# A change to a kernel

A Trainium2 kernel in raw Bass. Each change is traced through the code before it is run; then its result is given, and at the end why.

## The inputs

From the reference program:

~~~python
D_MODEL = 1024
BATCH = 1
SEQ = 512
DEPTH = 1
N_HEADS = 8
HEAD_DIM = 64
ATTN_WIDTH = N_HEADS * HEAD_DIM
KV_RANK = 128
IDX_HEADS = 8
IDX_DIM = 64
TOPK_MAX = 256
Q_BLOCK = 128
CHUNK = 128
GMLP_GROUPS = 4
GMLP_GROUP_DIM = 128
GMLP_WIDTH = GMLP_GROUPS * GMLP_GROUP_DIM
NUM_BUCKETS = 32
MAX_DISTANCE = 128
N_GROUPS = 4
EXPERTS_PER_GROUP = 8
N_EXPERTS = N_GROUPS * EXPERTS_PER_GROUP
TOP_K_INNER = 2
D_FF_EXPERT = 256
EPS = 1e-6
IN_SIZES = (ATTN_WIDTH, KV_RANK, IDX_HEADS * IDX_DIM, IDX_DIM, IDX_HEADS, GMLP_WIDTH, GMLP_WIDTH, D_MODEL, D_MODEL)
IN_COLS = ATTN_WIDTH + KV_RANK + IDX_HEADS * IDX_DIM + IDX_DIM + IDX_HEADS + 2 * GMLP_WIDTH + 2 * D_MODEL
DEPTH_2 = 2
N_HEADS_2 = 16
ATTN_WIDTH_2 = N_HEADS_2 * HEAD_DIM
DILATED_PATTERNS = ((128, 1), (512, 4), (2048, 16))
N_GROUPS_2 = len(DILATED_PATTERNS)
FOX_Q_BLOCK = 128
ROT_DIM = HEAD_DIM // 4
ROPE_THETA = 500000.0
D_FF = -(-8 * D_MODEL // (3 * 256)) * 256
RMS_EPS = 1e-6
NEG_INF = -1e30
def setup_inputs(seed=0):
    out = dict(first_inputs(seed))
    for name, value in second_inputs(seed + 1).items():
        if name != "x":
            out[name + "_2"] = value
    return out
def setup_inputs(seed=0):
    import zlib
    import numpy as np
    out = dict(_drawn_inputs(seed))
    spreads = {}
    factors = {'kv_norm_g': 4.367,
     'ln_v_g': 8.0,
     'ln_v_b': 5.228,
     'b_spatial': 8.0,
     'norm1_g': 3.17,
     'router_expert_b': 2.69,
     'final_norm_g': 4.301,
     'a_norm_2': 8.0,
     'b_norm_2': 6.675,
     'final_norm_2': 7.146,
     'ffn_norm_2': 5.805}
    for name, (base, spread) in spreads.items():
        noise = np.random.default_rng([zlib.crc32(name.encode()), seed]).standard_normal(out[name].shape)
        drawn = base * np.exp(spread * noise) if base else spread * noise
        out[name] = __import__('jax').numpy.asarray(drawn.astype(out[name].dtype))
    for name, factor in factors.items():
        out[name] = (out[name] * factor).astype(out[name].dtype)
    return out
~~~

## The kernel

This version passes the check below. Parts that the changes do not touch are left out, as marked.

~~~python
import concourse.bass as bass
from concourse import mybir
from contextlib import ExitStack
F32 = mybir.dt.float32
F32R = mybir.dt.float32r
I32 = mybir.dt.int32
ALU = mybir.AluOpType
ACT = mybir.ActivationFunctionType
AXX = mybir.AxisListType.X
P = 128
T = 512
NT = T // P
D = 1024
KD = D // P
# ... lines 15 to 17 left out
NE = 32
NG = 4
EPG = NE // NG
FE = 256
# ... lines 22 to 29 left out
R = 64
SLOTS = 50
TRIPS = SLOTS // 2 - 1
# ... lines 33 to 60 left out
def two_blocks_kernel(nc, a):
# ... lines 62 to 176 left out
    both = at("both", AR + 26.75, [P, NT, NE], F32R)
# ... lines 178 to 188 left out
    w_first = at("w_first", AR + 32, [P, 3, 2048])
    w_ring = [at("w_ring0", AR + 56, [P, 3, 2048]), at("w_ring1", AR, [P, 3, 2048])]
    up_high = at("up_high", 45, [P, 2, KD, 2 * FE], F32R)
    up_low = at("up_low", 77, [P, 2, KD, 2 * FE], F32R)
    xg = at("xg", 29, [R, 2, D])
    xt = at("xt", AR + 24, [P, 2, KD, 2 * R], F32R)
    lower = at("lower", AR + 81, [R, 2 * FE])
    gated = at("gated", AR + 83, [R, 2 * FE])
    sg = at("sg", AR + 85, [R, FE])
    he = at("he", AR + 86, [R, FE])
    het = at("het", AR + 87, [P, 2, R])
    y_out = at("y_out", AR + 88, [R, 2, D])
# ... lines 201 to 240 left out
    bank = [ctx.enter_context(nc.psum_tensor(f"bank{i}", [P, 512], F32)) for i in range(8)]
    G = bank[0:4]
# ... lines 243 to 324 left out
    rt_out = sem("rt_out")
# ... lines 326 to 329 left out
    m_part = sem("m_part")
    rt_slots = sem("rt_slots")
    m_first = sem("m_first")
    m_gate3 = sem("m_gate3")
    m_up3 = sem("m_up3")
    m_dn3 = sem("m_dn3")
    m_high = sem("m_high")
    m_low = sem("m_low")
# ... lines 338 to 349 left out
    m_scat0 = sem("m_scat0")
    m_scat1 = sem("m_scat1")
# ... lines 352 to 358 left out
    m_down = sem("m_down")
    m_y = sem("m_y")
# ... lines 361 to 408 left out
    m_up = [[m_up00, m_up01], [m_up10, m_up11]]
# ... lines 410 to 413 left out
    def index_queries(h):
        return (qi_first if h < 4 else qi_last)[:, h % 4, :], slice(DH * (h % 2), DH * (h % 2) + DH)
# ... lines 416 to 445 left out
    AO_FILL += [("last", 0, 0), ("tile", 1), ("last", 1, 0), ("last", 0, 1), ("tile", 2), ("last", 1, 1),
                ("last", 0, 2), ("tile", 3), ("last", 1, 2), ("last", 0, 3), ("last", 1, 3)]
# ... lines 448 to 458 left out
    def ffn_part(r, half, i):
        part = 1 - i if r == 2 and half else i
        return 4 * part, min(4, FF_ROUNDS[r] - 4 * part)
# ... lines 462 to 466 left out
    def _(sp):
        def load(n, slot, pieces):
            if not isinstance(n, int) or n >= 2:
# ... lines 470 to 535 left out
        def slot_of(j):
            return sp.value_load(slot_expert[0:1, bass.ds(j, 1)] if not isinstance(j, int)
                                 else slot_expert[0:1, j:j + 1], min_val=0, max_val=NE - 1)
        def gate(ring, e, done):
            sp.dma_start(ring[:, 0, :].rearrange("p (k n) -> p k n", k=KD), expert("w_gate", e)).then_inc(done, 16)
        def up(ring, e, done):
            sp.dma_start(ring[:, 1, :].rearrange("p (k n) -> p k n", k=KD), expert("w_up", e)).then_inc(done, 16)
        def down(ring, e, done):
            sp.dma_start(ring[:, 2, :].rearrange("p (k n) -> p k n", k=2), expert("w_down", e)).then_inc(done, 16)
# ... lines 545 to 551 left out
        gate(w_first, 0, m_first)
        up(w_first, 0, m_first)
        down(w_first, 0, m_first)
        gate(w_ring[0], 1, m_up[0][0])
        up(w_ring[0], 1, m_up[0][1])
        load_wide(B_DIL, a["a_w_in_2"][0], 0, 3 * D * GROUP_ORDER[0])
        for t in range(NT):
            sp.wait_ge(nm_rows, NT + t + 1)
            sp.dma_start(d_rows[t * P:(t + 1) * P, :], xn[:, t, :]).then_inc(rows_stored, 16)
            if t == 1:
                sp.wait_ge(wo_out, 8)
                gate(w_ring[1], 2, m_up[1][0])
                up(w_ring[1], 2, m_up[1][1])
                down(w_ring[1], 2, m_dn[1])
        sp.wait_ge(rt_out, NT)
        down(w_ring[0], 1, m_dn[0])
        sp.wait_ge(m_low, 1)
        gate(w_first, 3, m_gate3)
        sp.wait_ge(m_low, 2)
        up(w_first, 3, m_up3)
        sp.wait_ge(m_low, 3)
        gate(w_ring[0], 4, m_up[0][0])
        sp.wait_ge(m_low, 4)
        up(w_ring[0], 4, m_up[0][1])
        def next_up(j, b):
            e = slot_of(j)
            sp.wait_ge(m_low, 2 * j - 3)
            gate(w_ring[b], e, m_up[b][0])
            sp.wait_ge(m_low, 2 * j - 2)
            up(w_ring[b], e, m_up[b][1])
        def next_down(j, b):
            e = slot_of(j)
            sp.wait_ge(m_down, j - 1)
            down(w_ring[b], e, m_dn[b])
        sp.wait_ge(rt_tables, 1)
        n_less = sp.value_load(trips[0:1, 1:2], min_val=NE // 2 - 1, max_val=TRIPS - 1)
        n_less2 = sp.value_load(trips[0:1, 2:3], min_val=NE // 2 - 2, max_val=TRIPS - 2)
        sp.wait_ge(m_down, 1)
        down(w_first, 3, m_dn3)
        sp.wait_ge(m_low, 5)
        gate(w_ring[1], 5, m_up[1][0])
        sp.wait_ge(m_low, 6)
        up(w_ring[1], 5, m_up[1][1])
        sp.wait_ge(m_down, 2)
        down(w_ring[0], 4, m_dn[0])
        next_up(6, 0)
        sp.wait_ge(m_low, 8)
        sp.dma_start(gw1[:, :], a["final_norm_g"].partition_broadcast(P)).then_inc(gains_loaded, 16)
        with sp.Fori(3, n_less) as i:
# ... lines 601 to 604 left out
        next_down(2 * n_less2 + 1, 1)
        next_up(2 * n_less2 + 3, 1)
        next_down(2 * n_less2 + 2, 0)
        next_down(2 * n_less2 + 3, 1)
# ... lines 609 to 718 left out
    def _(pe):
# ... lines 720 to 777 left out
        def by_rows(n, mov_k, act, k0, kn, outs, free, done, start, stop, order=0):
            block_ready(n)
            wh, wl = weights(n % 2, mov_k)
            for t in range(NT):
                if start and free is not None:
# ... lines 783 to 797 left out
        def tall(n, j0, before=None):
            block_ready(n)
            wh, wl = weights(n % 2, 8)
            for m in range(2):
# ... lines 802 to 804 left out
                for k in range(KD):
                    c = slice(m * P, (m + 1) * P)
# ... lines 807 to 847 left out
        def index_scores(unit):
# ... lines 849 to 852 left out
            out, cols, k = SB[unit % 2], slice(qt * P, (qt + 1) * P), (qt + 1) * P
# ... lines 854 to 856 left out
        for i in range(4):
            n, c = B_U + i // 2, slice(i % 2 * P, i % 2 * P + P)
# ... lines 859 to 869 left out
        with pe.Fori(0, 2) as it:
            for c in range(2):
# ... lines 872 to 874 left out
                for m in range(2):
                    j = 20 + 2 * c + m
                    pe.wait_ge(in_evac, 4 * it + j - 7)
                    for k in range(KD):
                        cc = slice(m * P, (m + 1) * P)
# ... lines 880 to 901 left out
        def attend(base, tile0, q_, k_, v_, sc_, pt_, mask, steps, each, heads=HH, turns=0):
            deep = 2
            units = NT * heads
            def scores(u):
# ... lines 906 to 908 left out
                for i in range(2):
                    rows = slice(DH * i, DH * i + DH)
# ... lines 911 to 954 left out
        def late_gate(i, k):
# ... lines 956 to 963 left out
            cc = slice((i % 2) * P, (i % 2 + 1) * P)
# ... lines 965 to 968 left out
        def picked(qt, h):
            if h == 0:
                pe.wait_ge(ix_masked, qt + 1)
            return slice(0, (qt + 1) * P), idx_r[:, qt, 0:(qt + 1) * P]
# ... lines 973 to 976 left out
        for b in range(4):
# ... lines 978 to 981 left out
            for m in range(4):
# ... lines 983 to 986 left out
                for k in range(4):
                    cc = slice(m * P, (m + 1) * P)
# ... lines 989 to 1013 left out
        for i in range(2 * NT + 2):
            if i >= 2:
# ... lines 1016 to 1020 left out
                if half:
                    last.then_inc(rt_out, 1)
# ... lines 1023 to 1049 left out
        def rows_come(b, uses):
            pe.wait_ge(m_gath[b], 16 * uses)
# ... lines 1052 to 1055 left out
        def turn_he():
            for c in range(2):
                last = pe.transpose(SB[0][:, c * R:(c + 1) * R], he[:, c:FE:2], ident[0:R, 0:R])
            last.then_inc(m_he_turned, 1)
        def up(j, b, before):
            pe.wait_ge(m_xt, j + 1)
            if isinstance(j, int) and j == 0:
                pe.wait_ge(m_part, 8)
            else:
                pe.wait_ge(m_high, 2 * j)
            for k in range(KD):
                if k == KD - 1 and before is not None:
                    pe.wait_ge(m_he, before + 1)
                pe.matmul(G[b][:, :], xt[:, b, k, :], up_high[:, b, k, :], start=(k == 0), stop=False)
            if before is not None:
                turn_he()
            pe.wait_ge(m_low, 2 * j + 2)
            for k in range(KD):
                last = pe.matmul(G[b][:, :], xt[:, b, k, :], up_low[:, b, k, :], start=False, stop=(k == KD - 1))
            last.then_inc(m_gu, 1)
        def down(j, ring, loaded, count, come=None):
            pe.wait_ge(m_het, j + 1)
            pe.wait_ge(loaded, count)
            w = ring[:, 2, :].rearrange("p (k n) -> p k n", k=2)
            pe.wait_ge(m_y, j + 1)
# ... lines 1081 to 1086 left out
            last.then_inc(m_down, 1)
        n_less = pe.value_load(trips[0:1, 1:2], min_val=NE // 2 - 1, max_val=TRIPS - 1)
# ... lines 1089 to 1095 left out
        down(0, w_first, m_first, 48, lambda: rows_come(1, 2))
        turn_rows(3, 1)
        up(2, 0, 1)
        down(1, w_ring[0], m_dn[0], 16, lambda: rows_come(0, 3))
        turn_rows(4, 0)
        up(3, 1, 2)
        down(2, w_ring[1], m_dn[1], 16, lambda: rows_come(1, 3))
        turn_rows(5, 1)
        up(4, 0, 3)
        down(3, w_first, m_dn3, 16, lambda: rows_come(0, 4))
        turn_rows(6, 0)
        up(5, 1, 4)
        down(4, w_ring[0], m_dn[0], 32, lambda: rows_come(1, 4))
        with pe.Fori(2, n_less) as i:
            turn_rows(2 * i + 3, 1)
            up(2 * i + 2, 0, 2 * i + 1)
            down(2 * i + 1, w_ring[1], m_dn[1], 16 * i, lambda: rows_come(0, i + 3))
            turn_rows(2 * i + 4, 0)
            up(2 * i + 3, 1, 2 * i + 2)
            down(2 * i + 2, w_ring[0], m_dn[0], 16 * i + 16, lambda: rows_come(1, i + 3))
        pe.wait_ge(m_he, 2 * n_less + 2)
        pe.matmul(SB[1][0:R, 0:R], ident[:, 0:R], ident[:, 0:R], start=True, stop=True)
        turn_he()
        down(2 * n_less + 1, w_ring[1], m_dn[1], 16 * n_less)
# ... lines 1120 to 1217 left out
        for v in range(6):
# ... lines 1219 to 1222 left out
            def scores(u):
                if u >= 2:
                    pe.wait_ge(at_read, unit0 - 32 + u)
                for i in range(4):
                    for w in (u, u + 1):
# ... lines 1228 to 1231 left out
                        rows = slice(DH * (h % 2), DH * (h % 2) + DH)
# ... lines 1233 to 1305 left out
        def swiglu(l):
            for r, chunks in enumerate(FF_ROUNDS):
# ... lines 1308 to 1310 left out
                def first_block(k):
# ... lines 1312 to 1321 left out
                    for m in range(2):
                        cc = slice(m * P, (m + 1) * P)
# ... lines 1324 to 1327 left out
                def up(i, peeled):
                    for c in range(1 if peeled else 0, 2):
# ... lines 1330 to 1333 left out
                        for m in range(2):
                            cc = slice(m * P, (m + 1) * P)
# ... lines 1336 to 1362 left out
        def first_fox(k):
# ... lines 1364 to 1366 left out
            for m in range(2):
                cc = slice(m * P, (m + 1) * P)
# ... lines 1369 to 1377 left out
        def project_fox(r, i, k):
# ... lines 1379 to 1385 left out
            if kind < 2:
                cc = slice(m * P, (m + 1) * P)
# ... lines 1388 to 1406 left out
        def diagonal(qt, h):
            return slice(qt * P, (qt + 1) * P), causal_r[:, :]
# ... lines 1409 to 1453 left out
    def _(act):
# ... lines 1455 to 1459 left out
        def split_high(n, slot, uses):
            act.wait_ge(raw_loaded[slot], 32 * uses)
            act.activation(w_high[:, slot, :], raw[:, slot, :], ACT.Copy).then_inc(high_done, 1)
# ... lines 1463 to 1484 left out
        def turned_high(dst, scale=None):
# ... lines 1486 to 1488 left out
            kw = {} if scale is None else {"scale": scale}
            act.activation(dst, TB[m % 2][:, :], ACT.Copy, **kw).then_inc(turn_high, 1)
        def turned_norm(g, n):
            for c in range(KD):
                turned_high(h_high[:, c, :], gcol[:, g, c:c + 1])
                if 1 <= c <= 4:
                    if c == 1:
                        act.wait_ge(raw_loaded[n % 2], 32 * (n // 2 + 1))
                    cols = slice(512 * (c - 1), 512 * c)
                    last = act.activation(w_high[:, n % 2, cols], raw[:, n % 2, cols], ACT.Copy)
# ... lines 1499 to 1506 left out
        for c in range(KD):
            if c < 4:
                cols = slice(512 * c, 512 * c + 512)
                act.activation(w_high[:, 0, cols], raw[:, 0, cols], ACT.Copy).then_inc(q_high if c < 3 else high_done, 1)
# ... lines 1511 to 1521 left out
        for i in range(2):
            for m in range(2):
                take(4 + 2 * i + m, qT[:, 2 * i + m, :], ACT.Copy, scale=-SCALE)
            ahead(B_Q + i)
        chunk[0] += 2
        for i in range(2):
            for m in range(2):
                j = 8 + 2 * i + m
                act.wait_ge(in_out, j + 1)
                for h in (4 * i + 2 * m, 4 * i + 2 * m + 1):
                    q_, rows = index_queries(h)
                    last = act.activation(q_[rows, :], G[j % 4][rows, :], ACT.Copy)
# ... lines 1534 to 1565 left out
        for m in range(4):
            act.wait_ge(kv_out, m + 1)
            act.activation(KT[:, m, :], G[m][:, :], ACT.Copy).then_inc(kv_copied, 1)
        phase_end(1)
        for t in range(NT):
            act.wait_ge(kv_out, 5 + t)
            act.activation(V[:, t, :], (SB + TB)[t][:, :], ACT.Copy).then_inc(kv_copied, 1)
        def attend(base, sc_, pt_, groups, empty, blocks, heads=HH):
            deep = 2
            def copy(u):
                k = (u // heads + 1) * P
                act.wait_ge(at_turned, base + u + 1)
                act.activation(pt_[:, u % deep, 0:k], T3[u % deep][:, 0:k], ACT.Copy).then_inc(at_copied, 1)
# ... lines 1579 to 1596 left out
        def take_gate(i):
            act.wait_ge(in_out, 28 + i + 1)
            act.activation(gates[:, 8 + i, :], G[2 + i % 2][:, :], ACT.Copy).then_inc(in_evac, 1)
        def gate_blocks(i):
            if i % 2:
                ahead(B_GATES + 4 + i // 2)
            if 2 <= i < 6:
                act.wait_ge(gm_mul, i - 1)
                act.activation(u_high[:, i - 2, :], uT[:, i - 2, :], ACT.Copy).then_inc(gm_high, 1)
# ... lines 1606 to 1612 left out
        def merged(c):
            act.wait_ge(pj_sum, c + 1)
            act.activation(merged_high[c // 4][:, c % 4, :], gates[:, c, :], ACT.Copy).then_inc(pj_high, 1)
# ... lines 1616 to 1624 left out
        def rows_ahead(n0, out, free, r, more=True, beside=None):
            root_table()
            for half in range(2):
                half_read()
                if more or half == 0:
                    ahead(n0 + 2 * half)
                if half == 0:
                    act.wait_ge(out, 4)
                    ahead(n0 + 1)
            for t in range(NT):
                norm_tile(NT * r + t, t, free, NT + t + 1)
                if beside:
                    beside(t)
            if more:
                act.wait_ge(out, 8)
                ahead(n0 + 3)
        def first_part(i):
            q, k = i // 4, 2 * (i % 4)
            if i == 0:
                act.wait_ge(wo_out, 8)
                act.wait_ge(m_first, 48)
            act.activation(up_high[:, 0, k:k + 2, FE * q:FE * q + FE],
                           w_first[:, q, 2 * k * P:2 * (k + 2) * P].rearrange("p (k n) -> p k n", k=2), ACT.Copy)\
               .then_inc(m_part, 1)
        def router_rows(t):
            for g in range(2):
                act.wait_ge(turned, chunk[0] + 1)
                act.activation(x_turn[:, 4 * g:4 * g + 4, t * P:(t + 1) * P],
                               TB[chunk[0] % 2][:, :].rearrange("p (k n) -> p k n", k=4), ACT.Copy)\
                   .then_inc(turn_free, 1)
                chunk[0] += 1
                if t:
                    first_part(2 * (t - 1) + g)
        rows_ahead(B_WOUT, wo_out, wo_free, 1, False, lambda t: router_rows(0) if t == NT - 2 else None)
        for t in range(1, NT):
            router_rows(t)
        first_part(6)
        first_part(7)
        phase_mark()
        def turned_he(j):
            act.wait_ge(m_he_turned, j + 1)
            act.activation(het[:, :, :], SB[0][:, 0:2 * R].rearrange("p (c n) -> p c n", c=2), ACT.Copy)\
               .then_inc(m_het, 1)
        def up_part(ring, b, q):
            act.activation(up_high[:, b, :, FE * q:FE * q + FE], ring[:, q, :].rearrange("p (k n) -> p k n", k=KD),
                           ACT.Copy).then_inc(m_high, 1)
        def up_next(j, b, ring, loaded, uses, q):
            act.wait_ge(loaded[q], 16 * uses)
            if q == 0 and (not isinstance(j, int) or j >= 2):
                act.wait_ge(m_gu, j - 1)
            up_part(ring, b, q)
        def rows_high(j, b):
            act.wait_ge(m_turned, j + 1)
            if not isinstance(j, int) or j >= 2:
                act.wait_ge(m_gu, j - 1)
            act.activation(xt[:, b, :, 0:R], TB[b][:, :].rearrange("p (k n) -> p k n", k=KD), ACT.Copy)\
               .then_inc(m_xt_high, 1)
        def gate(j, b):
            act.wait_ge(m_gu, j + 1)
            if not isinstance(j, int) or j >= 1:
                act.wait_ge(m_gated, 2 * j)
# ... lines 1686 to 1691 stand in the diff
        act.activation(g_exp[:, :, :], g_exp[:, :, :], ACT.Exp)
        act.activation(rv[:, 5, :], rv[:, 5, :], ACT.Exp).then_inc(rt_exp, 1)
        phase_mark()
        act.wait_ge(rt_tables, 1)
# ... lines 1696 to 1720 stand in the diff
            norm_tile(2 * NT + t, t, y_summed, t + 1)
        phase_mark()
        for c in range(KD):
            turned_high(h_high[:, c, :], gg[:, c:c + 1])
            if c == 1:
                norm_tile(2 * NT + NT - 1, NT - 1, y_summed, NT)
                split_high(B_DIL + 1, (B_DIL + 1) % 2, (B_DIL + 1) // 2 + 1)
            if 2 <= c < 2 + NT:
                second_squares(c - 2)
            if c == 6:
                half_read()
                ahead(B_DIL)
        phase_mark()
        def empty_pair(v, i):
            kind, q = divmod(i, 4)
            pair, kh = slot_parts(v, q)
            for t in (2 * pair, 2 * pair + 1) if kh else ():
                m = 12 * v + 4 * kind + t
                act.wait_ge(dl_out, m + 1)
                dst = dV[:, v % 2, t, :] if kind == 2 else qk[:, 4 * kind + t, :]
                act.activation(dst, bank_of(v, kind, t)[:, :], ACT.Copy, scale=r12[:, order_of(v), t:t + 1])\
                   .then_inc(dl_evac, 1)
        def next_block(v, i):
            kind, q = divmod(i, 4)
            pair, kh = slot_parts(v, q)
            if pair == 1:
                if kh == 0:
                    half_read()
                ahead(B_DIL + (3 * v + kind) * 2 + kh)
        ao_groups = groups_after(AO_STEPS, AO_ENDS)
        def after_group(f):
            what = AO_FILL[f]
            if what[0] == "chunk":
                act.wait_ge(ao_out, f + 1)
                act.activation(h_high[:, what[1], :], G[2 + f % 2][:, :], ACT.Copy).then_inc(ao_high, 1)
            elif what[0] == "tile":
                act.wait_ge(ao_out, f + 1)
                act.activation(h_high[:, 4:8, what[1] * P:what[1] * P + P],
                               G[2 + f % 2][:, :].rearrange("p (k n) -> p k n", k=4), ACT.Copy).then_inc(ao_high, 1)
            elif what[2] == NT - 1:
                act.wait_ge(ao_out, f + 1)
                ahead(B_AOUT + (0 if what[0] == "first" else 2) + what[1])
        act.wait_ge(row_moved, 32)
        for i in range(2, 12):
            empty_pair(0, i)
            next_block(0, i)
        unit0 = 32
        for v in range(6):
            g = group_of(v)
            chunk[0] += 8
            hu = 2 if g == 0 else 4
            w = T // hu
            per_tile = HH // hu
            units = NT * per_tile
            def copy(u):
                act.wait_ge(at_turned, unit0 + u + 1)
                act.activation(dPT[:, u % 3, :], TB[u % 2][:, :], ACT.Copy).then_inc(at_copied, 1)
            sums = msm[:, 1, 0, :] if g == 0 else dms[:, g - 1, 1, :]
            def merge_weights(t):
                act.wait_ge(mg_exp_in, NT * (v // 3) + t + 1)
# ... lines 1781 to 1828 left out
            norm_tile(NT * 4 + t, t, ao_free, AO_FILL.index(("last", 1, t)) + 1)
# ... lines 1830 to 1833 left out
        def swiglu(l):
            for r, chunks in enumerate(FF_ROUNDS):
                n0 = B_FFN[l] + FF_BLOCK[r]
                f0 = 22 * l + FF_CHUNK[r]
                with act.Fori(0, chunks // 2) as i:
                    for c in range(2):
# ... lines 1840 to 1844 left out
                        act.activation(act_high[:, bass.ds(c + 2 * i, 1), :],
                                       gu[:, c, :].rearrange("p (o n) -> p o n", o=1), ACT.Copy).then_inc(ff_high, 1)
                if r == 2:
                    if l == 0:
                        act.wait_ge(fo_loaded, 32)
                        act.activation(fw_split[:, :, 0:16], fw_raw[:, :, :], ACT.Copy).then_inc(fo_high, 1)
# ... lines 1851 to 1865 left out
        def empty_fox(r, i):
# ... lines 1867 to 1870 left out
            if kind == 0:
                act.activation(dst, G[2 + j % 2][:, :], ACT.Copy, scale=-SCALE).then_inc(fo_evac, 1)
            elif kind == 1:
                act.activation(dst, G[2 + j % 2][:, :], ACT.Copy).then_inc(fo_evac, 1)
            else:
                act.activation(dst, G[2 + j % 2][:, 0:QUAD * DH], ACT.Copy).then_inc(fo_evac, 1)
# ... lines 1877 to 1887 left out
        act.activation(lgT[:, :], SB[0][0:32, :], ACT.Copy).then_inc(fo_high, 1)
# ... lines 1889 to 1916 left out
    def _(dve):
# ... lines 1918 to 1931 left out
        def sub(out, x, y):
            return dve.tensor_tensor(out=out, in0=x, in1=y, op=ALU.subtract)
        chunk = [0]
        highs = [0]
        def turned_low(dst, high, scale=None):
# ... lines 1937 to 1940 left out
            if scale is None:
                last = sub(dst, TB[m % 2][:, :], high.bitcast(F32))
            else:
                last = dve.scalar_tensor_tensor(out=dst, in0=TB[m % 2][:, :], scalar=scale,
                                                in1=high.bitcast(F32), op0=ALU.mult, op1=ALU.subtract)
# ... lines 1946 to 1951 left out
        def norm_tile(q, t, dst, wide=None, turned=False):
            dve.wait_ge(nm_root, q + 1)
            step(dve.reciprocal(rstd[:, t:t + 1], rms[:, t:t + 1]))
            if wide is None:
# ... lines 1956 to 1966 left out
        def turned_norm(g):
            for c in range(KD):
                turned_low(h_low[:, c, :], h_high[:, c, :], None if g is None else gcol[:, g, c:c + 1])
# ... lines 1970 to 2017 left out
        for h in range(3, HH):
            bias_row(h)
            if h < HH - 1:
                c = h - 3
                dve.wait_ge(qi_high, c + 1)
                for head in (2 * c, 2 * c + 1):
                    q_, rows = index_queries(head)
                    other = slice(P - DH, P) if head % 2 == 0 else slice(0, DH)
# ... lines 2026 to 2140 left out
        def onto_x(out, free, r, wide=None):
            for half in range(2):
                for t in range(NT):
# ... lines 2144 to 2146 left out
                    if half and t:
                        norm_tile(NT * r + t - 1, t - 1, xn, wide, wide is not None)
            norm_tile(NT * r + NT - 1, NT - 1, xn, wide, wide is not None)
# ... lines 2150 to 2161 left out
        def up_part(ring, b, q):
            dve.tensor_tensor(out=up_low[:, b, :, FE * q:FE * q + FE],
                              in0=ring[:, q, :].rearrange("p (k n) -> p k n", k=KD),
                              in1=up_high[:, b, :, FE * q:FE * q + FE].bitcast(F32),
                              op=ALU.subtract).then_inc(m_low, 1)
        dve.wait_ge(m_part, 4)
        up_part(w_first, 0, 0)
        for t in range(NT):
            dve.wait_ge(rt_out, t + 1)
# ... lines 2171 to 2223 left out
                 SB[0][:, 0:NT * NE].unsqueeze(1).broadcast_to([P, 2, NT * NE])))
        step(reduce(posf[:, :], r2[:, :, :], ALU.add))
        step(dve.scalar_tensor_tensor(out=cut7[:, :, :], in0=by_pair(posf).broadcast_to([P, 2 * NT, steps_of]),
                                      scalar=1.0 / R,
                                      in1=cst[:, C_SLOT + 1:C_SLOT + T // R].unsqueeze(1)
                                      .broadcast_to([P, 2 * NT, steps_of]), op0=ALU.mult, op1=ALU.is_ge))
        step(reduce(cut[:, :], cut7[:, :, :], ALU.add))
        step(dve.scalar_tensor_tensor(out=row_of[:, :], in0=cut[:, :], scalar=float(-R), in1=posf[:, :],
                                      op0=ALU.mult, op1=ALU.add))
        dve.wait_ge(m_idx, 6)
        step(dve.tensor_tensor(out=row_hot[:, :, :],
                               in0=cst[:, C_SLOT:C_SLOT + R].unsqueeze(1).broadcast_to([P, 2 * NT, R]),
                               in1=by_pair(row_of).broadcast_to([P, 2 * NT, R]), op=ALU.is_equal))
        mul(row_hot[:, :, :], row_hot[:, :, :], by_pair(id_less).broadcast_to([P, 2 * NT, R]))
        step(add(own[:, :], own[:, :], cut[:, :]))
        dve.wait_ge(rt_counted, 3)
        ends = G[0][:, 0:NE]
        step(dve.scalar_tensor_tensor(out=starts[:, :], in0=G[0][:, NE:2 * NE], scalar=float(NE - 1), in1=slots,
                                      op0=ALU.add, op1=ALU.subtract))
        places(over, starts[:, :])
        step(dve.scalar_tensor_tensor(out=over[:, :], in0=cut[:, :], scalar=1.0, in1=over[:, :],
                                      op0=ALU.min, op1=ALU.mult))
        step(add(posf[:, :], own[:, :], over[:, :]))
        dve.tensor_tensor(out=slot_hot[:, :, :],
                          in0=cst[:, C_SLOT:C_SLOT + SLOTS].unsqueeze(1).broadcast_to([P, 2 * NT, SLOTS]),
                          in1=by_pair(posf).broadcast_to([P, 2 * NT, SLOTS]),
                          op=ALU.is_equal).then_inc(rt_ready, 1)
        step(dve.tensor_tensor(out=slotf[:, :, :], in0=ends[0:1, :].unsqueeze(1).broadcast_to([1, SLOTS - NE, NE]),
                               in1=cst[0:1, C_SLOT:C_SLOT + SLOTS - NE].unsqueeze(2).broadcast_to([1, SLOTS - NE, NE]),
                               op=ALU.is_le))
        dve.wait_ge(rt_counted, 4)
        step(dve.tensor_scalar(second[:, :], SB[0][0:R, 0:SLOTS], float(T - OOB), float(-T), ALU.is_ge, ALU.mult))
        dve.scalar_tensor_tensor(out=slot_tokens[:, :], in0=SB[0][0:R, 0:SLOTS], scalar=float(OOB), in1=second[:, :],
                                 op0=ALU.add, op1=ALU.add).then_inc(rt_slots, 1)
        dve.tensor_scalar(slot_rows[:, :], SB[0][0:R, 0:SLOTS], float(OOB), None, ALU.add).then_inc(rt_slots, 1)
        dve.tensor_copy(slote[:, 0:NE], cst[0:1, C_SLOT:C_SLOT + NE])
        step(reduce(slote[:, NE:SLOTS], slotf[:, :, :], ALU.add))
        step(dve.tensor_scalar(slot_expert[:, :], slote[:, :], float(NE - 1), None, ALU.min))
        step(dve.tensor_scalar(cnt[0:1, 0:1], ends[0:1, NE - 1:NE], float(NE), None, ALU.add))
        step(dve.tensor_scalar(slote[:, 0:TRIPS], cst[0:1, C_SLOT:C_SLOT + 2 * TRIPS:2], cnt[0:1, 0:1], None,
                               ALU.is_lt))
        step(reduce(posf[0:1, 0:1], slote[:, 0:TRIPS], ALU.add))
        step(dve.tensor_scalar(posf[0:1, 1:2], posf[0:1, 0:1], -1.0, None, ALU.add))
        step(dve.tensor_scalar(posf[0:1, 2:3], posf[0:1, 0:1], -2.0, None, ALU.add))
        dve.tensor_copy(trips[:, 0:3], posf[0:1, 0:3]).then_inc(rt_tables, 1)
        phase_mark()
        m_scat = [m_scat0, m_scat1]
        m_gath = [m_gath0, m_gath1]
        def rows(j, b):
            dve.wait_ge(m_xt_high, j + 1)
            sub(xt[:, b, :, R:2 * R], TB[b][:, :].rearrange("p (k n) -> p k n", k=KD),
                xt[:, b, :, 0:R].bitcast(F32)).then_inc(m_xt, 1)
        def inner(j, b):
            dve.wait_ge(m_lower, j + 1)
            for q in range(2):
                half = slice(FE * q, FE * q + FE)
                add(gated[:, half], lower[:, half], G[b][0:R, half]).then_inc(m_gated, 1)
            dve.wait_ge(m_silu, j + 1)
            dve.wait_ge(m_gated, 2 * j + 2)
            mul(he[:, :], sg[:, :], gated[:, FE:2 * FE]).then_inc(m_he, 1)
# ... lines 2284 to 2308 stand in the diff
        n_less = dve.value_load(trips[0:1, 1:2], min_val=NE // 2 - 1, max_val=TRIPS - 1)
        n_less2 = dve.value_load(trips[0:1, 2:3], min_val=NE // 2 - 2, max_val=TRIPS - 2)
        dve.wait_ge(rt_exp, 1)
        step(reduce(row(1), g_exp[:, :, :], ALU.add))
        step(dve.reciprocal(row(2), row(1)))
        step(dve.tensor_scalar(row(6), row(5), 1.0, None, ALU.add))
# ... lines 2315 to 2333 stand in the diff
            dve.wait_ge(m_gath[b], 16 * n_trips + 16)
            dve.tensor_copy(xg[:, b, 0:1], G[2][0:R, 0:1])
        phase_mark()
        dve.wait_ge(gains_loaded, 32)
        mul(gg[:, :], gcol[:, NORM_A, :], gcol[:, 6, :])
        for t in range(NT):
            dve.wait_ge(tile_loaded[t], 48)
            step(dve.scalar_tensor_tensor(out=X[:, t, :], in0=y_in[:, 0, t, :], scalar=gate_w[:, 0, t:t + 1],
                                          in1=X[:, t, :], op0=ALU.mult, op1=ALU.add))
            dve.scalar_tensor_tensor(out=X[:, t, :], in0=y_in[:, 1, t, :], scalar=gate_w[:, 1, t:t + 1],
                                     in1=X[:, t, :], op0=ALU.mult, op1=ALU.add).then_inc(y_summed, 1)
        phase_mark()
        dve.wait_ge(y_summed, NT)
        for c in range(KD):
            turned_low(h_low[:, c, :], h_high[:, c, :], gg[:, c:c + 1])
            if 1 <= c <= NT:
                t = c - 1
                dve.wait_ge(nm_root, 2 * NT + t + 1)
                step(dve.reciprocal(rstd[:, t:t + 1], rms[:, t:t + 1]))
                dve.scalar_tensor_tensor(out=xn[:, t, :], in0=X[:, t, :], scalar=rstd[:, t:t + 1], in1=gw1[:, :],
                                         op0=ALU.mult, op1=ALU.mult).then_inc(nm_rows, 1)
            if c == KD - 1:
                dve.wait_ge(nm_root, 4 * NT)
                step(dve.reciprocal(rstd2[:, :], rms[:, :]))
                mul(r12[:, 0, :], rstd[:, :], rstd2[:, :]).then_inc(nm_rows, NT)
        phase_mark()
        stored = [dl_stored0, dl_stored1]
        def rotate(v, kind):
            order = order_of(v)
            dve.wait_ge(dl_evac, 12 * v + 4 * (kind + 1))
            qv = qk[:, 4 * kind:4 * kind + 4, :].rearrange("p a (h d) -> p a h d", h=HH)
            x1, x2 = qv[:, :, :, 0:8], qv[:, :, :, 8:16]
            cos = cst[:, C_COS + 64 * order:C_COS + 64 * order + 32].rearrange("p (a f) -> p a f", f=8)\
                .unsqueeze(2).broadcast_to([P, 4, 8, 8])
            sin = cst[:, C_SIN + 64 * order:C_SIN + 64 * order + 32].rearrange("p (a f) -> p a f", f=8)\
                .unsqueeze(2).broadcast_to([P, 4, 8, 8])
            mul(rot[:, 0], x1, cos)
            mul(rot[:, 1], x2, sin)
            mul(rot[:, 2], x2, cos)
            step(mul(rot[:, 3], x1, sin))
            sub(x1, rot[:, 0], rot[:, 1])
            add(x2, rot[:, 2], rot[:, 3]).then_inc(dl_rot, 1)
            dve.wait_ge(dl_rot, 2 * v + kind + 1)
        ao_groups = groups_after(AO_STEPS, AO_ENDS)
        def after_group(f):
            what, g_ = AO_FILL[f], G[2 + f % 2]
            if what[0] == "chunk":
                dve.wait_ge(ao_high, what[1] + 1)
                sub(h_low[:, what[1], :], g_[:, :], h_high[:, what[1], :].bitcast(F32)).then_inc(ao_free, 1)
            elif what[0] == "tile":
                dve.wait_ge(ao_high, 4 + what[1] + 1)
                part = (slice(0, P), slice(4, 8), slice(what[1] * P, what[1] * P + P))
                sub(h_low[part], g_[:, :].rearrange("p (k n) -> p k n", k=4), h_high[part].bitcast(F32))\
                   .then_inc(ao_free, 1)
            else:
                dve.wait_ge(ao_out, f + 1)
                half, t = what[1:]
                if what[0] == "last":
                    dve.wait_ge(ao_free, AO_FILL.index(("first", half, t)) + 1)
                x = X[:, t, 512 * half:512 * half + 512]
                add(x, g_[:, :], x).then_inc(ao_free, 1)
# ... lines 2395 to 2403 left out
        for v in range(6):
# ... lines 2405 to 2413 left out
            def merge_in(t):
                c = slice(HH * t, HH * t + HH)
# ... lines 2416 to 2420 left out
            def merge_scale(t):
                c = slice(HH * t, HH * t + HH)
# ... lines 2423 to 2453 left out
            for u in range(units):
# ... lines 2455 to 2468 left out
                cols = slice(c0, c0 + 2 * hu - 1, 2)
# ... lines 2470 to 2541 left out
        dve.scalar_tensor_tensor(out=fz[:, :, :], in0=fz[:, :, :], scalar=0.0, in1=fe[:, :, :],
                                 op0=ALU.min, op1=ALU.subtract).then_inc(fo_f, 1)
# ... lines 2544 to 2554 left out
            def decay(t, h, k):
                if t == 0 and h == 0:
                    dve.wait_ge(fo_ncb[r % 2], 16 * (r // 2 + 1))
                return ncb[r % 2][:, h, 0:k]
            if r < 3:
                attend(96 + 16 * r, 28 + NT * r, fsc, decay, fo_tok, None, None, QUAD)
            else:
                attend(96 + 16 * r, 28 + NT * r, fsc, decay, fo_tok, out_groups[:-1] + [out_groups[-1][:-2]], add_fox, QUAD)
            for m in range(2):
                turned_low(o_low[:, 2 * r + m, :], o_high[:, 2 * r + m, :])
        for g in out_groups[-1][-2:]:
            add_fox(g)
        phase_mark()
        for g in range(16, 24):
            add_fox(g)
            half, t, _, _ = out_group(g)
            if half and t:
                norm_tile(6 * NT + t - 1, t - 1, xn)
        norm_tile(6 * NT + NT - 1, NT - 1, xn)
        phase_mark()
        turned_norm(5)
        swiglu(1)
        phase_end(14)
    @block.gpsimd
    def _(pool):
        def split_low(n, slot):
            pool.wait_ge(high_done, n + 1)
            for q in range(4):
                cols = slice(512 * q, 512 * q + 512)
                last = pool.tensor_tensor(out=w_low[:, slot, cols], in0=raw[:, slot, cols],
                                          in1=w_high[:, slot, cols].bitcast(F32), op=ALU.subtract)
            last.then_inc(low_done, 1)
        def split_pairs(n0, pairs):
            with pool.Fori(0, pairs) as i:
                for c in range(2):
                    split_low(n0 + c + 2 * i, (n0 + c) % 2)
        vecs = [(gcol[:, i, :], v) for i, v in enumerate([a["norm1_g"][0], a["norm2_g"][0], a["a_norm_2"][0],
                                                          a["ffn_norm_2"][0], a["b_norm_2"][0], a["ffn_norm_2"][1], a["final_norm_g"]])]
        def column(i):
            dst, v = vecs[i]
            return pool.dma_start(dst, v.rearrange("(k p) -> p k", p=P), allow_slow_non_contiguous=True)
        column(0).then_inc(gcol_loaded, 16)
        def low_quarter(q, slot):
            cols = slice(512 * q, 512 * q + 512)
            pool.tensor_tensor(out=w_low[:, slot, cols], in0=raw[:, slot, cols], in1=w_high[:, slot, cols].bitcast(F32),
                               op=ALU.subtract).then_inc(q_low if q < 3 else low_done, 1)
        for q in range(4):
            pool.wait_ge(q_high if q < 3 else high_done, q + 1 if q < 3 else 1)
            low_quarter(q, 0)
        split_low(1, 1)
        pool.dma_start(kvg[:, :], a["kv_norm_g"][0].rearrange("(p o) -> p o", o=1)).then_inc(gcol_loaded, 16)
        split_low(2, 0)
        for n in (3, 4):
            split_low(n, n % 2)
            for i in range(3 * n - 8, 3 * n - 5):
                column(i).then_inc(vec_loaded, 16)
        pool.dma_start(ids[:, :], a["pairs"]).then_inc(vec_loaded, 16)
        split_low(5, 1)
        split_pairs(6, 9)
        split_low(B_DIL - 1, (B_DIL - 1) % 2)
        pool.wait_ge(low_done, B_DIL)
# ... lines 2616 to 2634 stand in the diff
            return slot_rows[:, j:j + 1] if isinstance(j, int) else slot_rows[:, bass.ds(j, 1)]
        def tokens_of(j):
            return slot_tokens[:, j:j + 1] if isinstance(j, int) else slot_tokens[:, bass.ds(j, 1)]
        def first_gather(j, b):
            pool.wait_ge(m_idx, 6)
            pool.indirect_dma_start(out=xg[:, b, :], out_offset=None, in_=d_rows,
                                    in_offset=bass.IndirectOffsetOnAxis(ap=slot_tokens[:, j:j + 1], axis=0),
                                    bounds_check=T - 1 + j, oob_is_err=False).then_inc(m_gath[b], 16)
        def gather(j, b, copies):
            pool.tensor_copy(gather_rows[:, b:b + 1], tokens_of(j)).then_inc(m_idx, 1)
            pool.wait_ge(m_idx, copies)
            pool.indirect_dma_start(out=xg[:, b, :], out_offset=None, in_=d_rows,
                                    in_offset=bass.IndirectOffsetOnAxis(ap=gather_rows[:, b:b + 1], axis=0),
                                    bounds_check=T - 1 + j, oob_is_err=False).then_inc(m_gath[b], 16)
        def scatter(j, b, copies, come=None):
            pool.tensor_copy(scatter_rows[:, b:b + 1], column(j)).then_inc(m_idx, 1)
            pool.wait_ge(m_idx, copies)
            if come is not None:
                pool.wait_ge(m_y, come)
            pool.indirect_dma_start(out=d_y, out_offset=bass.IndirectOffsetOnAxis(ap=scatter_rows[:, b:b + 1], axis=0),
                                    in_=y_out[:, b, :], in_offset=None,
                                    bounds_check=2 * T - 1 + j, oob_is_err=False).then_inc(m_scat[b], 16)
        def step(j, b):
            pool.wait_ge(m_turned, j + 1)
            gather(j + 2, b, 2 * j + 1)
            pool.wait_ge(m_y, j - 1)
            scatter(j - 3, 1 - b, 2 * j + 2)
        first_gather(0, 0)
        first_gather(1, 1)
        pool.wait_ge(rt_slots, 2)
        pool.wait_ge(rt_tables, 1)
        n_trips = pool.value_load(trips[0:1, 0:1], min_val=NE // 2, max_val=TRIPS)
        n_less2 = pool.value_load(trips[0:1, 2:3], min_val=NE // 2 - 2, max_val=TRIPS - 2)
        for j in range(3):
            pool.wait_ge(m_turned, j + 1)
            first_gather(j + 2, j % 2)
        step(3, 1)
        with pool.Fori(2, n_trips) as i:
            step(2 * i, 0)
            step(2 * i + 1, 1)
        for j in range(2):
            pool.wait_ge(m_y, 2 * n_less2 + 3 + j)
            scatter(2 * n_less2 + 1 + j, 1 - j, 4 * n_trips + 1 + j)
        pool.wait_ge(m_scat[1], 16 * n_less2 + 16)
        scatter(2 * n_less2 + 3, 1, 4 * n_trips + 3, 2 * n_less2 + 5)
        split_low(B_DIL + 1, (B_DIL + 1) % 2)
        split_pairs(B_DIL + 2, 3)
        unit0 = 32
        for v in range(5):
            n, g, hf = B_DIL + 8 + 6 * v, group_of(v), v // 3
            def store(t):
                if g:
                    pool.wait_ge(at_done, NT * (v + 1) + t + 1)
                    pool.dma_start(d_o[g - 1, t:T:NT, HALF * hf:HALF * hf + HALF], o_st[:, t, :])\
                        .then_inc([dl_stored0, dl_stored1][t % 2], 16)
            split_pairs(n, 1)
            store(0)
            split_pairs(n + 2, 1)
            for t in range(1, NT):
                store(t)
            unit0 += NT * HH // (2 if g == 0 else 4)
# ... lines 2696 to 2763 left out
~~~

## The check

Each version is built for the chip and then run in the instruction-level simulator with its race detector on. The run must end, and the outputs must be finite and agree with the reference within bounds. A version can fail by a data race, a semaphore race, a deadlock, NaN or inf, wrong values, a read of memory that it has not written, or a refusal by the build. The simulator fills memory that was never written with NaN and refuses most reads of bytes that still belong to an earlier tile.

## Change 1, to the kernel above

~~~diff
--- before.py
+++ after.py
@@ -1686,6 +1686,13 @@
             act.activation(lower[:, :], G[b][R:2 * R, :], ACT.Copy).then_inc(m_lower, 1)
             act.wait_ge(m_gated, 2 * j + 1)
             act.activation(sg[:, :], gated[:, 0:FE], ACT.Silu).then_inc(m_silu, 1)
+        m_scat = [m_scat0, m_scat1]
+        def out(j, b, i):
+            act.wait_ge(m_down, j + 1)
+            if not isinstance(i, int) or i:
+                act.wait_ge(m_scat[b], 16 * i)
+            act.activation(y_out[:, b, 0:512], G[2][0:R, :], ACT.Copy)
+            act.activation(y_out[:, b, 512:1024], G[3][R:2 * R, :], ACT.Copy).then_inc(m_y, 1)
         for q in range(2):
             up_next(1, 1, w_ring[0], m_up[0], 1, q)
         act.wait_ge(rt_exp_in, 1)
@@ -1696,25 +1703,30 @@
         rows_high(0, 0)
         n_less = act.value_load(trips[0:1, 1:2], min_val=NE // 2 - 1, max_val=TRIPS - 1)
         n_less2 = act.value_load(trips[0:1, 2:3], min_val=NE // 2 - 2, max_val=TRIPS - 2)
-        def period(j, b, ring, loaded, uses):
+        def period(j, b, ring, loaded, uses, i=None):
             gate(j - 1, 1 - b)
+            if i is not None:
+                out(j - 2, b, i)
             up_next(j + 1, 1 - b, ring, loaded, uses, 0)
             rows_high(j + 1, 1 - b)
             turned_he(j - 1)
             up_next(j + 1, 1 - b, ring, loaded, uses, 1)
         rows_high(1, 1)
         period(1, 1, w_ring[1], m_up[1], 1)
-        period(2, 0, w_first, [m_gate3, m_up3], 1)
-        period(3, 1, w_ring[0], m_up[0], 2)
+        period(2, 0, w_first, [m_gate3, m_up3], 1, 0)
+        period(3, 1, w_ring[0], m_up[0], 2, 0)
         with act.Fori(2, n_less) as i:
-            period(2 * i, 0, w_ring[1], m_up[1], i)
-            period(2 * i + 1, 1, w_ring[0], m_up[0], i + 1)
-        period(2 * n_less2 + 2, 0, w_ring[1], m_up[1], n_less2 + 1)
+            period(2 * i, 0, w_ring[1], m_up[1], i, i - 1)
+            period(2 * i + 1, 1, w_ring[0], m_up[0], i + 1, i - 1)
+        period(2 * n_less2 + 2, 0, w_ring[1], m_up[1], n_less2 + 1, n_less2)
         gate(2 * n_less2 + 2, 0)
+        out(2 * n_less2 + 1, 1, n_less2)
         turned_he(2 * n_less2 + 2)
         gate(2 * n_less2 + 3, 1)
+        out(2 * n_less2 + 2, 0, n_less)
         split_high(B_DIL, B_DIL % 2, B_DIL // 2 + 1)
         turned_he(2 * n_less2 + 3)
+        out(2 * n_less2 + 3, 1, n_less)
         root_table()
         phase_mark()
         for t in range(NT - 1):
@@ -2284,25 +2296,19 @@
         def up_next(j, b, q, ring):
             dve.wait_ge(m_high, 2 * j + q - 1)
             up_part(ring, b, q)
-        def out(j, b, i):
-            dve.wait_ge(m_down, j + 1)
-            if not isinstance(i, int) or i:
-                dve.wait_ge(m_scat[b], 16 * i)
-            dve.tensor_copy(y_out[:, b, 0:512], G[2][0:R, :])
-            dve.tensor_copy(y_out[:, b, 512:1024], G[3][R:2 * R, :]).then_inc(m_y, 1)
-        def period(j, b, i=None, ring=None):
+        def period(j, b, ring=None):
             ring = w_ring[1 - b] if ring is None else ring
             inner(j - 1, 1 - b)
-            if i is not None:
-                out(j - 2, b, i)
             up_next(j + 1, 1 - b, 0, ring)
             rows(j + 1, 1 - b)
             up_next(j + 1, 1 - b, 1, ring)
         dve.drain().then_inc(m_y, 1)
-        dve.wait_ge(m_low, 3)
-        up_next(1, 1, 1, w_ring[0])
+        dve.wait_ge(m_part, 8)
+        up_part(w_first, 0, 1)
         rows(0, 0)
         rows(1, 1)
+        up_next(1, 1, 0, w_ring[0])
+        up_next(1, 1, 1, w_ring[0])
         period(1, 1, ring=w_ring[1])
         dve.wait_ge(rt_tables, 1)
         n_trips = dve.value_load(trips[0:1, 0:1], min_val=NE // 2, max_val=TRIPS)
@@ -2315,19 +2321,16 @@
         step(dve.reciprocal(row(7), row(6)))
         step(mul(gate_w[:, 0, :], row(7), row(2)))
         step(mul(gate_w[:, 1, :], gate_w[:, 0, :], row(5)))
-        period(2, 0, 0, w_first)
-        period(3, 1, 0)
+        period(2, 0, w_first)
+        period(3, 1)
         with dve.Fori(2, n_less) as i:
-            period(2 * i, 0, i - 1)
-            period(2 * i + 1, 1, i - 1)
-        period(2 * n_less2 + 2, 0, n_less2)
+            period(2 * i, 0)
+            period(2 * i + 1, 1)
+        period(2 * n_less2 + 2, 0)
         inner(2 * n_less2 + 2, 0)
-        out(2 * n_less2 + 1, 1, n_less2)
         inner(2 * n_less2 + 3, 1)
-        out(2 * n_less2 + 2, 0, n_less)
         dve.wait_ge(high_done, B_DIL + 1)
         sub(w_low[:, B_DIL % 2, :], raw[:, B_DIL % 2, :], w_high[:, B_DIL % 2, :].bitcast(F32)).then_inc(low_done, 1)
-        out(2 * n_less2 + 3, 1, n_less)
         for b in range(2):
             dve.wait_ge(m_scat[b], 16 * n_trips)
             dve.tensor_copy(y_out[:, b, 0:1], G[2][0:R, 0:1])
@@ -2616,19 +2619,6 @@
         pool.memset(xg[:, :, :], 0.0).then_inc(m_idx, 6)
         m_gath = [m_gath0, m_gath1]
         m_scat = [m_scat0, m_scat1]
-        def up_low_part(ring, b, q):
-            for k in range(0, KD, 2):
-                part = (slice(0, P), b, slice(k, k + 2), slice(FE * q, FE * q + FE))
-                last = pool.tensor_tensor(out=up_low[part],
-                                          in0=ring[:, q, FE * k:FE * k + 2 * FE].rearrange("p (k n) -> p k n", k=2),
-                                          in1=up_high[part].bitcast(F32), op=ALU.subtract)
-            last.then_inc(m_low, 1)
-        pool.wait_ge(m_part, 8)
-        pool.wait_ge(m_low, 1)
-        up_low_part(w_first, 0, 1)
-        pool.wait_ge(rt_out, NT)
-        pool.wait_ge(m_high, 1)
-        up_low_part(w_ring[0], 1, 0)
         pool.wait_ge(rt_slots, 1)
         pool.wait_ge(rows_stored, 16 * NT)
         def column(j):
~~~

### Trace

1. The hunks in order.
- Act, first hunk: adds `m_scat` and `out(j, b, i)`. It waits on `m_down` and `m_scat[b]`, copies `G[2][0:R, :]` and `G[3][R:2 * R, :]` into `y_out[:, b, :]`, and increments `m_y`.
- Act, second hunk: `period` takes `i` and calls `out(j - 2, b, i)` after `gate`; three tail calls of `out` are added.
- DVE, first hunk: removes `out`. The low parts (slot 0, q=1) and (slot 1, q=0) of `up_low` move here; `dve.wait_ge(m_low, 3)` goes.
- DVE, second hunk: drops the `i` arguments and the three tail `out` calls. The closing copies stay.
- Pool: removes `up_low_part` with its waits on `m_part`, `m_low`, `rt_out`, `m_high`.

2. Operands. ScalarE reads fp32 PSUM and writes `y_out` in SBUF. The second copy reads from partition 64 and writes from partition 0, the same form as `act.activation(lower[:, :], G[b][R:2 * R, :], ACT.Copy)`. Shapes are [64, 512] on both sides. The DVE `up_part` is the existing helper. Nothing is allocated.

3. Counts on `m_y` and `m_scat`. `dve.drain().then_inc(m_y, 1)` gives 1, and out(j) raises it to j+2. The act calls are out(0,0,0), out(1,1,0), then (2i-2,0,i-1) and (2i-1,1,i-1), then (2·n_less2,0,n_less2), followed by the three tail calls. These match the removed DVE arguments one for one. Pool `step(j)` waits `m_y >= j - 1` and scatters slot j-3, which is exactly out(j-3). PE down(j) waits `m_y >= j + 1`, which is out(j-1). Could act's first increment stand in for the drain's? out(0) waits `m_down >= 1`, and down(0) waits `m_y >= 1`, so the drain comes first. The increment sits on the second copy, on a queue that the Trainium skill, PSUM — Partial Sum Buffer, calls strict FIFO for ScalarE.

4. Can act's new waits close a cycle? In period(j), out(j-2) needs down(j-2). On PE that stands after up(j-1) and needs `m_het >= j - 1`, from turned_he(j-2) in act's period(j-1), and `m_y >= j - 1`, from out(j-3), also in period(j-1). The weight load waits `m_down >= j - 3`. For j=2: down(0) needs turned_he(0) from period(1), `m_first` 48 and `rows_come(1, 2)`, the pool's gather of slot 3 after `m_turned >= 2`. None of these needs act past that point. For j=4: out(2,0,1) waits `m_scat[0] >= 16`, the scatter of slot 0 in `step(3, 1)`, which needs `m_turned >= 4` (before up(2) on PE) and `m_y >= 2`. Tail, with N = 2·n_less2: out(N+1) needs turned_he(N+1) from period(N+2); out(N+2) follows turned_he(N+2); out(N+3) follows turned_he(N+3) and waits scatter N+1, which needs `m_y >= N + 3` from out(N+1). Every wait points backwards.

5. Increments of `m_low`. All now come from DVE, in the order (0,q0)=1, (0,q1)=2, (1,q0)=3, (1,q1)=4. SP's `m_low` 1 to 4 guard `w_first` gate, `w_first` up, `w_ring[0]` gate, `w_ring[0]` up, which is the same order. PE up(0) waits 2 and up(1) waits 4. up_next(1,1,0) waits `m_high >= 1` and up_next(1,1,1) waits 2, the two act copies of slot 1. `m_part >= 8` covers first_part(7). The counts agree.

6. Progress of the new DVE prologue. rows(0,0) needs act rows_high(0,0). rows(1,1) needs rows_high(1,1), hence `m_turned >= 2`; the PE lines 1089 to 1095 are left out. The two `m_high` increments come before `act.wait_ge(rt_exp_in, 1)`, independent of DVE's position. up(0) needs `m_low >= 2`, which is now issued before rows(0,0).

7. The removed pool waits. `up_low` lies at 77 with 2·8·512·4 bytes = 32 KiB. Did `pool.wait_ge(rt_out, NT)` protect an earlier tenant? DVE has already waited `rt_out >= t + 1` for t up to 3, so that order is kept. `pool.wait_ge(m_low, 1)` ordered two incrementing engines, and only one remains. The pool's next instructions are gathers into `xg`, behind `rt_slots`, `rows_stored` and `m_idx`; they depend on none of the dropped waits.

8. First act write of `y_out` at AR+88. It follows down(0), which follows the DVE drain, so earlier DVE work on those bytes has ended. Later writes wait on `m_scat[b]`.

9. PSUM in the loop. Act reads G[2] and G[3] after `m_down >= j + 1`, and PE rewrites them after `m_y`. DVE reads only G[0], G[1] and TB there. No second engine meets banks 2 and 3 in the loop.

10. The DVE tail. It keeps `dve.wait_ge(m_scat[b], 16 * n_trips)`, then `dve.tensor_copy(y_out[:, b, 0:1], G[2][0:R, 0:1])`. Before the change, the removed out(N+3,1,n_less) stood directly in front and carried `dve.wait_ge(m_down, N + 4)`, so the last down had finished writing G[2] before either closing copy. That wait has gone to act. Take n_trips=16, n_less=15, n_less2=14, N=28. For b=0 the wait is `m_scat[0] >= 256`, the sixteen even slots 0 to 30. Scatter 30 is issued after `pool.wait_ge(m_y, 32)`, which is out(30). So the b=0 copy is ordered after down(30) and out(30) only.

11. What orders that copy against down(31)? down(31) waits `m_het >= 32` and `m_y >= 32`, and is released by the same out(30). DVE's earlier instructions do not cover it: inner(31,1) waits `m_lower` and `m_silu`, which follow up(31), and `high_done >= B_DIL + 1` comes from `split_high`, which act issues before turned_he(31). The matmul lines 1081 to 1086 of `down` are left out, but `out` reading G[2] after `m_down` shows that down writes that bank; by the copy `G[2][0:R, :]` this includes partitions 0 to 63. The DVE read of `G[2][0:R, 0:1]` therefore has no order with PE's write in down(31), nor with act's read in out(31). The Trainium skill, PSUM — Partial Sum Buffer, states that any two engines on one bank and quadrant collide, reads against reads included.

12. The b=1 copy waits `m_scat[1] >= 256`, scatter 31, behind `come` = `m_y >= 33`, which is out(31). It is ordered, as is the following read of G[2] for `xg`, apart from the b=0 case it shares if the loop at 2334 is the same loop. The b=0 write of `y_out[:, 0, 0:1]` follows out(30) through the scatter.

13. Weighing. The counts, the operands and the progress of the expert loop hold, so the build and the loop should go through. The one open place is the closing b=0 copy, whose read of G[2] lost its `m_down` wait. The missing order is structural and holds for every trip count; the copied value is overwritten garbage, so wrong outputs are not expected. The forecast is that the race detector reports the DVE read of G[2] against the last down or the last act copy.

Verdict before the run: it fails with a data race (chance of passing: 14 in 100).

### Result

The version failed with a data race.

~~~text
PsumBankConflict: PSUM bank conflict (core 0): DVE READ(bank2) and the earlier PE WRITE(bank2) both use PSUM bank 2, partitions 0-31, and nothing orders them: the earlier instruction is PE instruction #2804 and engine DVE is only synchronized with PE instructions through #2800.
Prior Instruction I-3467 :  PE Matmult wait:S[m_y]>=R[PE_tmp_3456] out=[dt.float32@bank2_set:[[512, 64], [1, 512]]] in=[dt.float32@w_ring1_167_set+4096:[[6144, 128], [1, 512]], dt.float32@het_176_set:[[128, 128], [1, 64]]] start_tensor_calc=True stop_tensor_calc=False tile_size=(128, 64) tile_position=(0, 0) 
Current Instruction I-14665 : DVE TensorCopy wait:S[m_scat0]>=R[DVE_tmp_14662] out=[dt.float32@y_out_177_set:[[2048, 64], [1, 1]]] in=[dt.float32@bank2_set:[[512, 64], [1, 1]]] 
~~~

## Trying a fix

Steps 10 and 11 found it: I-14665, waiting on `m_scat0`, is the closing b=0 `dve.tensor_copy`, and I-3467 is a `down` matmul into bank 2. DVE needs `m_y >= 2 * n_less2 + 5`, the last `out`, which also covers act's reads.

~~~diff
--- before.py
+++ after.py
@@ -2332,4 +2332,5 @@
         dve.wait_ge(high_done, B_DIL + 1)
         sub(w_low[:, B_DIL % 2, :], raw[:, B_DIL % 2, :], w_high[:, B_DIL % 2, :].bitcast(F32)).then_inc(low_done, 1)
+        dve.wait_ge(m_y, 2 * n_less2 + 5)
         for b in range(2):
             dve.wait_ge(m_scat[b], 16 * n_trips)
~~~

`out(2 * n_less2 + 3, 1, n_less)` raises `m_y` to 2·n_less2 + 5 after the last `down` and after act's reads, so both closing copies follow them. The count equals the one the pool's last scatter uses. Nothing that this `out` needs comes later on DVE, so no cycle arises. The remaining risk is a second fault behind this one, in left-out lines where PE or SP reuse the banks or `y_out`. Chance of passing: 84 in 100.

The patched version passed the check.

The pass confirms that one `m_y` wait before the closing loop orders all four dummy copies, the b=0 `xg` one included, after the last `down` and act's last `out`. The patched version was not run on a chip. The patch cures the fault and keeps the whole change. It makes the b=0 copies wait for the last `out`, as they did before the change. No other printed line needs mending.

## Why change 1 failed

Before the change, `out(2 * n_less2 + 3, 1, n_less)` stood directly in front of the closing loop on DVE. Its `m_down` wait protected the dummy copies, and act's `out` took it away.

The deciding rule comes from the Trainium skill, PSUM — Partial Sum Buffer: two engines on one bank and quadrant at once raise a collision error. On a chip (not run) an overlap would end the run with status 1004, so the harm is real though timing dependent. A colliding read can also return wrong data, and act's read in the last `out` feeds `y_out` and the last scatter.

The trace in hindsight. Steps 10 and 11 decided it; the recount with n_trips=16 holds (256, `m_y` 32 and 33). Step 4 is false in "The weight load waits `m_down >= j - 3`": for slot 3 SP waits `m_down >= 1`, not 2 (j=5), for slot 4 `m_down >= 2`, not 3 (j=6), slot 1 waits on `rt_out` and slot 2 on `wo_out`; the formula fits `next_down` only. Step 13's "overwritten garbage" rests on nothing printed, and its reason for expecting no wrong outputs looks only at the copied value: on a chip a collision could also spoil act's read in the last `out`. The "if" of step 12 holds: the printed `xg` copy stands in the same closing loop, so its b=0 read of `G[2]` lacked the same order. Steps 6 and 11 leaned on left-out lines; the message confirms that `down` writes bank2 over 64 partitions, and names the PE write of the two candidates. The unordered act read is closed in the patched version, whose pass also clears the loop counts in the simulator.

To carry over. When a PSUM evacuation moves to another engine, list the waits that leave the old engine's stream with it, and check every remaining access to that bank there, dummy copies included, against the last matmul and the new reader.
